# A change to a kernel

A Trainium2 kernel in Tile. Each change is traced through the code before it is run; then its result is given, and at the end why.

## The inputs

From the reference program:

~~~python
D_MODEL = 2048
BATCH = 1
SEQ = 512
DEPTH = 1
MIX_WIDTH = D_MODEL
ATTN_WIDTH = MIX_WIDTH // 2
SSM_WIDTH = MIX_WIDTH - ATTN_WIDTH
ATTN_HEAD_DIM = 128
ATTN_HEADS = ATTN_WIDTH // ATTN_HEAD_DIM
MOBA_BLOCK = 256
MOBA_TOPK = 3
Q_CHUNK = 32
SSM_HEAD_DIM = 64
SSM_HEADS = SSM_WIDTH // SSM_HEAD_DIM
SSM_GROUPS = 2
SSM_HEADS_PER_GROUP = SSM_HEADS // SSM_GROUPS
SSM_STATE = 128
SSM_CONV = 4
SSD_CHUNK = 128
XBC_WIDTH = SSM_WIDTH + 2 * SSM_GROUPS * SSM_STATE
IN_COLS = 3 * ATTN_WIDTH + SSM_WIDTH + XBC_WIDTH + SSM_HEADS
SPLIT_POINTS = (ATTN_WIDTH, 2 * ATTN_WIDTH, 3 * ATTN_WIDTH,
                3 * ATTN_WIDTH + SSM_WIDTH, 3 * ATTN_WIDTH + SSM_WIDTH + XBC_WIDTH)
D_FF = 5632
FFN_CONV = 3
EPS = 1e-6
kernel_name = "hymba_moba_ssd_convglu"
_drawn_inputs = setup_inputs
def setup_inputs(seed: int = 0) -> dict:
    key = jax.random.key(seed)
    ks = jax.random.split(key, 17)
    def nrm(k, shape, scale):
        return jax.random.normal(k, shape, jnp.float32) * scale
    x = nrm(ks[0], (BATCH, SEQ, D_MODEL), 1.0)
    norm1_w = 1.0 + nrm(ks[1], (DEPTH, D_MODEL), 0.02)
    w_in = nrm(ks[2], (DEPTH, D_MODEL, IN_COLS), D_MODEL ** -0.5)
    q_norm_w = 1.0 + nrm(ks[3], (DEPTH, ATTN_HEAD_DIM), 0.02)
    k_norm_w = 1.0 + nrm(ks[4], (DEPTH, ATTN_HEAD_DIM), 0.02)
    ssm_conv_w = nrm(ks[5], (DEPTH, SSM_CONV, XBC_WIDTH), SSM_CONV ** -0.5)
    ssm_conv_b = nrm(ks[6], (DEPTH, XBC_WIDTH), 0.02)
    dt0 = jnp.exp(jax.random.uniform(ks[7], (DEPTH, SSM_HEADS), jnp.float32,
                                     minval=math.log(1e-3), maxval=math.log(1e-1)))
    dt_bias = dt0 + jnp.log(-jnp.expm1(-dt0))
    a_log = jnp.log(jax.random.uniform(ks[8], (DEPTH, SSM_HEADS), jnp.float32, minval=1.0, maxval=16.0))
    d_skip = 1.0 + nrm(ks[9], (DEPTH, SSM_HEADS), 0.1)
    ssm_norm_w = 1.0 + nrm(ks[10], (DEPTH, SSM_WIDTH), 0.02)
    w_out = nrm(ks[11], (DEPTH, MIX_WIDTH, D_MODEL), MIX_WIDTH ** -0.5)
    norm2_w = 1.0 + nrm(ks[12], (DEPTH, D_MODEL), 0.02)
    w_up = nrm(ks[13], (DEPTH, D_MODEL, 2 * D_FF), D_MODEL ** -0.5)
    ffn_conv_w = nrm(ks[14], (DEPTH, FFN_CONV, 2 * D_FF), FFN_CONV ** -0.5)
    ffn_conv_b = nrm(ks[15], (DEPTH, 2 * D_FF), 0.02)
    w_down = nrm(ks[16], (DEPTH, D_FF, D_MODEL), D_FF ** -0.5)
    return {"x": x, "norm1_w": norm1_w, "w_in": w_in, "q_norm_w": q_norm_w, "k_norm_w": k_norm_w,
            "ssm_conv_w": ssm_conv_w, "ssm_conv_b": ssm_conv_b, "dt_bias": dt_bias, "a_log": a_log,
            "d_skip": d_skip, "ssm_norm_w": ssm_norm_w, "w_out": w_out, "norm2_w": norm2_w,
            "w_up": w_up, "ffn_conv_w": ffn_conv_w, "ffn_conv_b": ffn_conv_b, "w_down": w_down}
def setup_inputs(seed=0):
    import zlib
    import numpy as np
    out = dict(_drawn_inputs(seed))
    spreads = {}
    factors = {'norm1_w': 2.95,
     'q_norm_w': 8.0,
     'k_norm_w': 8.0,
     'ssm_conv_b': 3.015,
     'ssm_norm_w': 4.67,
     'norm2_w': 4.558,
     'ffn_conv_b': 4.542,
     'd_skip': 24.324}
    for name, (base, spread) in spreads.items():
        noise = np.random.default_rng([zlib.crc32(name.encode()), seed]).standard_normal(out[name].shape)
        drawn = base * np.exp(spread * noise) if base else spread * noise
        out[name] = __import__('jax').numpy.asarray(drawn.astype(out[name].dtype))
    for name, factor in factors.items():
        out[name] = (out[name] * factor).astype(out[name].dtype)
    return out
~~~

## The kernel

This version passes the check below. Parts that the changes do not touch are left out, as marked.

~~~python
import math
from contextlib import ExitStack
import concourse.bass as bass
import concourse.tile as tile
from concourse import mybir
from concourse._compat import with_exitstack
import concourse._compat as _compat
def _warn_once_fixed(msg, *args, **kwargs):
    kwargs.pop("level", None)
    pass
_compat.warn_once_per_call_stack = _warn_once_fixed
_compat.log.warn_once_per_call_stack = _warn_once_fixed
try:
    import concourse.bass as _b
    _b.log.warn_once_per_call_stack = _warn_once_fixed
except Exception:
    pass
F32 = mybir.dt.float32
F32R = mybir.dt.float32r
BF = mybir.dt.bfloat16
AF = mybir.ActivationFunctionType
OP = mybir.AluOpType
AX = mybir.AxisListType
D = 2048
S = 512
NK = D // 128
DH = 128
NH = 8
FF = 5632
NF = FF // 128
EPS = 1e-6
NEG = -1e30
# ... lines 33 to 37 left out
NPC = _n
_PC["fcw"], _PC["fcb"], NPF = 0, 264, 352
OT = [x for j in range(8) for x in (j, j + 8)]
PASSES = [(0, 7), (7, 8), (15, 7)]
KT1, KT3, K11, KT2, K21, K22, KT4 = range(7)
PLACE = [4, 5, 0, 6, 2, 3, 7]
KIND = {"P5": KT1, "P7": KT3, "P1": K11, "P6": KT2, "P2": K21, "P3": K22, "P4": KT4}
def plan():
    L = []
    def fm(c0):
        L.extend(("fm", c0, h) for h in range(2))
    XB = 4096
    L.extend(("wide", XB, k) for k in range(0, NK, 2))
    fm(XB + 1024), fm(XB + 1280)
    L.extend(("z0", h, k) for h in range(2) for k in range(0, NK, 2))
    def pair(p):
        h = 2 * p
        fm(h * DH), fm(1024 + h * DH), fm(h * DH + DH)
        L.extend(("v", p, k) for k in range(0, NK, 4))
        fm(1024 + h * DH + DH)
    pair(0), pair(1)
    for i in range(4):
        fm(XB + 512 + i * 128)
    fm(XB + 1024 + 128), fm(XB + 1280 + 128)
    L.extend(("wide", 3072 + 512, k) for k in range(0, NK, 2))
    pair(2), pair(3)
    return L
OK_ORDER = list(range(8, 16)) + list(range(8))
def layout(x, norm1_w, w_in, q_norm_w, k_norm_w, ssm_conv_w, ssm_conv_b, dt_bias, a_log,
           d_skip, ssm_norm_w, w_out, norm2_w, w_up, ffn_conv_w, ffn_conv_b, w_down):
    import numpy as np
    c = np.ascontiguousarray
    xT = c(x[0].T.reshape(NK, 128, S))
    W = w_in[0].reshape(NK, 128, -1)
    def pack(blk):
        return blk.transpose(1, 0, 2).reshape(128, -1)
    wi, wz = [], []
    for kind, a, k in plan():
        if kind == "fm":
            wi.append(pack(W[k * 8:k * 8 + 8, :, a:a + 128]))
        elif kind == "wide":
            wi.append(pack(W[k:k + 2, :, a:a + 512]))
        elif kind == "v":
            wi.append(pack(W[k:k + 4, :, 2048 + a * 256:2048 + a * 256 + 256]))
        else:
            blk = W[k:k + 2]
            if a == 0:
                blk = np.concatenate([blk[:, :, 3072:3072 + 248], blk[:, :, 5632:5648]], axis=2)
            else:
                blk = blk[:, :, 3072 + 248:3072 + 512]
            wz.append(pack(blk))
    wi, wz = c(np.stack(wi)), c(np.stack(wz))
    Wo = w_out[0].reshape(NK, 128, NK, 128)
    first = [np.concatenate([Wo[OK_ORDER[k:k + 2], :, t] for t in OT[:4]], axis=2) for k in range(0, NK, 2)]
    wo = c(np.stack([pack(f) for f in first]
                    + [pack(Wo[OK_ORDER[k:k + 8], :, t]) for t in OT[4:] for k in (0, 8)]))
    Wu = w_up[0].reshape(2, 8, 128, 2, FF // 128, 128)
    wu = c(Wu.transpose(4, 3, 0, 2, 1, 5).reshape(-1, 128, 1024))
    Wd = w_down[0].reshape(NF // 2, 2, 128, NK // 2, 2, 128)
    wds = [Wd[f:f + n].transpose(3, 4, 1, 2, 0, 5).reshape(NK // 2, 4, 128, n * 128) for f, n in PASSES]
    pp = np.zeros((128, NPC), x.dtype)
    pf = np.zeros((128, NPF), x.dtype)
    def put(name, arr, pp=pp):
        pp[:, _PC[name]:_PC[name] + arr.shape[1]] = arr
# ... lines 102 to 113 left out
class Paced:
    def __init__(self, eng, key, clk):
        self.eng, self.key, self.clk = eng, key, clk
# ... lines 117 to 133 left out
    def __getattr__(self, name):
        fn = getattr(self.eng, name)
        def call(out, *args, **kw):
            c = self.clk
            t = c[self.key]
            if c["last"][0] != self.key and self.key != "pe":
                t = max(t, c["last"][1])
            c[self.key] = t + self.cost(name, out, args)
            c["last"] = (self.key, c[self.key])
            return fn(out, *args, **kw)
        return call
@with_exitstack
def body(ctx, tc, xT, wi, wz, wo, wu, wd0, wd1, wd2, pp, pf, outT, dbg={}):
    nc = tc.nc
    clk = {"pe": 0.0, "act": 0.0, "dve": 0.0, "pool": 0.0, "last": ("pe", 0.0)}
    V, A_, T, G = (Paced(e, k, clk) for e, k in
                   ((nc.vector, "dve"), (nc.scalar, "act"), (nc.tensor, "pe"), (nc.gpsimd, "pool")))
    spaces = iter(range(100))
    consts = ctx.enter_context(tc.tile_pool(name="consts", bufs=1))
    pstack = ExitStack()
    psum = pstack.enter_context(tc.tile_pool(name="psum", bufs=4, space=bass.MemoryType.PSUM))
    dram = ctx.enter_context(tc.tile_pool(name="scratch", bufs=1, space=bass.MemoryType.DRAM))
    ab, cw, work, pre = ExitStack(), ExitStack(), ExitStack(), ExitStack()
    wpool = ab.enter_context(tc.tile_pool(name="w", bufs=3))
    def space(pool, n):
        pool.tile([128, n // 4], F32, name="space%d" % next(spaces), bufs=1)
    abp = ab.enter_context(tc.tile_pool(name="ab", bufs=1))
    cpool = cw.enter_context(tc.tile_pool(name="c", bufs=1, side="right"))
    wk = work.enter_context(tc.tile_pool(name="work", bufs=1, side="right"))
    ctx.enter_context(tc.manual_schedule())
    def acc_tile():
        return psum.tile([128, 512], F32, name="acc", bufs=5)
    def sm_tile():
        return psum.tile([128, 512], F32, name="sm", bufs=3)
    RW = 1024
    WT, BEHIND_256 = 640, 112
    BEHIND = 2.5
    pieces = []
    raw_q = []
    state = {"dma": 0, "split": 0}
    def add_chunk(src, width, cuts, uses):
        ci = len(raw_q)
        raw_q.append((src, width))
        o = 0
        for w, u in zip(cuts, uses):
            pieces.append((ci, o, w, u))
            o += w
    raws, his, ready = {}, {}, {}
    def issue_dma(upto):
        while state["dma"] <= min(upto, len(raw_q) - 1):
            ci = state["dma"]
            src, width = raw_q[ci]
            r = wpool.tile([128, RW], F32, name="raw")
            if ci == 0:
                nc.sync.dma_start(r[:, :512], src[:, :512])
                nc.sync.dma_start(r[:, 512:width], src[:, 512:])
            else:
                nc.sync.dma_start(r[:, :width], src)
            raws[ci] = r
            state["dma"] += 1
    def issue_split(upto):
        while state["split"] <= min(upto, len(pieces) - 1):
# ... lines 196 to 199 left out
            h = wpool.tile([128, WT], F32R, name="hi")[:, c:c + w]
            l = wpool.tile([128, WT], F32R, name="lo")[:, c:c + w]
            src = raws[ci][:, o:o + w]
            clk["last"] = ("pe", clk["pe"])
            A_.activation(h, src, AF.Copy)
            V.tensor_tensor(l, src, h.bitcast(F32), op=OP.subtract)
            his[i] = (h, l)
            ready[i] = clk["dve"]
            state["split"] += 1
    def dump(n, ap):
        if n in dbg:
            nc.sync.dma_start(dbg[n], ap)
    A = [abp.tile([128, S], F32R, name=f"A{k}") for k in range(NK)]
    B = [abp.tile([128, S], F32R, name=f"B{k}") for k in range(NK)]
    C = [cpool.tile([128, S], F32, name=f"C{k}") for k in range(NK)]
    par = consts.tile([128, NPC], F32, name="par")
    identf = consts.tile([128, 128], F32, name="identf")
    identb = consts.tile([128, 128], BF, name="identb")
    tri = consts.tile([128, 128], F32, name="tri")
    ones = consts.tile([128, 128], F32, name="ones")
    maskb = consts.tile([128, 256], BF, name="maskb")
    rbc = consts.tile([128, S], F32, name="rbc")
    rstd = consts.tile([128, 4], F32, name="rstd")
    epsms = consts.tile([128, 4], F32, name="epsms")
    nhalf = consts.tile([128, 8], F32, name="nhalf")
    ebase = consts.tile([128, 1], F32, name="ebase")
    ea_log = consts.tile([128, 16], F32, name="ea_log")
    def pc(name, i=0, n=1):
        o = _PC[name] + i
        return (p2["par"] if name[0] == "f" else par)[:, o:o + n]
    def make_consts():
# ... lines 231 to 235 left out
        G.affine_select(tri, tri, pattern=[[1, 128]], base=0, channel_multiplier=-1,
                        compare_op=OP.is_ge, fill=0.0)
        G.affine_select(identf, identf, pattern=[[1, 128]], base=0, channel_multiplier=-1,
                        compare_op=OP.is_equal, fill=0.0)
# ... lines 240 to 242 left out
        V.memset(maskb[:, 128:], NEG)
    def stat_mm(ssq, p=None):
        p = sm_tile() if p is None else p
        for t in range(4):
            T.matmul(p[:, t:t + 1], ssq[:, t * 128:(t + 1) * 128], ones[:, 0:1], start=True, stop=True)
        V.tensor_scalar(rstd, p[:, 0:4], 1.0 / D, EPS, op0=OP.mult, op1=OP.add)
    def stat_bc(p=None):
        p = sm_tile() if p is None else p
        for t in range(4):
            T.transpose(p[:, t * 128:(t + 1) * 128], rstd[:, t:t + 1].to_broadcast([128, 128]), identf)
        A_.activation(rbc, p, AF.Copy)
    def g_norm1(ssq):
        yield
        stat_mm(ssq)
        V.tensor_scalar(epsms, rstd, EPS, None, op0=OP.mult)
        G.tensor_tensor(rstd, rstd, nhalf[:, 0:4], op=OP.pow)
        G.tensor_tensor(ea_log, ebase.to_broadcast([128, 16]), pc("alog", 0, 16), op=OP.pow)
        yield
        stat_bc()
        st["n1"] = True
    def tmp():
        return wk.tile([128, 516], F32, name="t", bufs=5)
    u_t = wk.tile([128, 516], F32, name="u")
    st = {}
    gens = []
    def spawn(g, urgent=False):
        step([g, 0.0, urgent, 0])
    def step(e):
# ... lines 271 to 286 left out
        elif say == "later":
            e[2] = False
    def advance(force=False):
        for e in list(gens):
            e[3] += 1
            ready_ = clk["pe"] >= e[1]
            if force or (e[2] and (ready_ or e[3] > 1)) or \
                    (ready_ and max(clk["act"], clk["dve"]) < clk["pe"] + BEHIND):
                step(e)
    locks = set()
    def lock(n):
        while n in locks:
            yield
        locks.add(n)
    def ssm_group(g):
        return dict(xs=wk.tile([128, 4, 512], F32, name="xs"),
                    Bf=wk.tile([128, S], F32, name="Bf"), Bt=wk.tile([128, 4, 128], F32, name="Bt"),
                    Cf=wk.tile([128, S], F32, name="Cf"), sz=wk.tile([128, 4, 512], F32, name="sz"))
    def g_conv(acc, ci, sg, kind, fi):
        V.tensor_tensor(u_t[:, 3:515], acc, rbc, op=OP.mult)
        t = tmp()
# ... lines 308 to 326 left out
    dtr = wk.tile([128, 4, 16], F32, name="dtr")
    loga = wk.tile([128, 4, 16], F32, name="loga")
    def g_dt():
# ... lines 330 to 332 left out
        xde = wk.tile([128, 512], F32, name="xde")
        na, e, s, s2, q = (xde[:, i * 64:(i + 1) * 64] for i in range(5))
        V.scalar_tensor_tensor(na, d, -1.0, d, op0=OP.mult, op1=OP.min)
        G.tensor_tensor(e, ebase.to_broadcast([128, 64]), na, op=OP.pow)
        for _ in range(4):
            yield
        V.tensor_scalar(s, e, 2.0, None, op0=OP.add)
        V.reciprocal(s, s)
        V.tensor_tensor(s, e, s, op=OP.mult)
        V.tensor_tensor(s2, s, s, op=OP.mult)
# ... lines 343 to 345 left out
        V.scalar_tensor_tensor(q, q, 1.0, s, op0=OP.add, op1=OP.mult)
        V.tensor_scalar(d, d, 0.0, None, op0=OP.max)
        V.scalar_tensor_tensor(d, q, 2.0, d, op0=OP.mult, op1=OP.add)
# ... lines 349 to 351 left out
    def g_ssm(g, sg):
# ... lines 353 to 355 left out
        acs = wk.tile([128, 4, 8], F32, name="acs")
        ex = wk.tile([128, 3, 4, 8], F32, name="ex")
        la = wk.tile([128, 4, 8], F32, name="la")
# ... lines 359 to 367 left out
        V.tensor_tensor(fl(1), fl(2), fl(0), op=OP.subtract)
        A_.activation(ex, ex, AF.Exp)
        h = wk.tile([128, 512], F32, name="h")
        yield
        pr = sm_tile()
        T.transpose(pr[:32, :128], acs.rearrange("p a b -> p (a b)"), identf)
        row = wk.tile([32, 128], F32, name="row")
        V.tensor_copy(row, pr[:32, :128])
        drow = dram.tile([4, 8, 128], F32, name="drow%d" % g)
# ... lines 377 to 386 left out
        for c in range(4):
            cs = slice(c * 128, (c + 1) * 128)
            E = [wk.tile([128, 4, 128], F32, name="E", bufs=2) for _ in range(2)]
# ... lines 390 to 399 left out
            xdt = wk.tile([128, 512], F32, name="xdt")
            xde = wk.tile([128, 512], F32, name="xde")
# ... lines 402 to 412 left out
            y = wk.tile([128, 512], F32, name="y")
# ... lines 414 to 432 left out
            ss = wk.tile([128, 1], F32, name="ss", bufs=2)
# ... lines 434 to 446 left out
    def g_q(acc, hd):
        qh = wk.tile([128, S], F32R, name="qh", bufs=2)
        ql = wk.tile([128, S], F32R, name="ql", bufs=2)
        A_.activation(qh, acc, AF.Copy, scale=pc("qw"))
        V.scalar_tensor_tensor(ql, acc, pc("qw"), qh.bitcast(F32), op0=OP.mult, op1=OP.subtract)
        sq = tmp()[:, :S]
        A_.activation(sq, acc, AF.Square)
        hd["q"] = (qh, ql)
        yield "soon"
        scq = wk.tile([128, 4], F32, name="scq", bufs=3)
        p = sm_tile()
        for t in range(4):
            T.matmul(p[:, t:t + 1], sq[:, t * 128:(t + 1) * 128], ones[:, 0:1], start=True, stop=True)
        V.scalar_tensor_tensor(scq, p[:, 0:4], 1.0 / DH, epsms, op0=OP.mult, op1=OP.add)
        G.tensor_tensor(scq, scq, nhalf[:, 0:4], op=OP.pow)
        V.tensor_scalar(scq, scq, DH ** -0.5, None, op0=OP.mult)
        hd["scq"] = scq
    def g_head(acc, hd):
        kt = wk.tile([128, S], F32, name="kt")
        A_.activation(kt, acc, AF.Copy, scale=pc("kw"))
        sq = tmp()[:, :S]
        A_.activation(sq, acc, AF.Square)
        yield "soon"
        rk = wk.tile([128, 4], F32, name="rk", bufs=2)
        p = sm_tile()
        for t in range(4):
            T.matmul(p[:, t:t + 1], sq[:, t * 128:(t + 1) * 128], ones[:, 0:1], start=True, stop=True)
        V.scalar_tensor_tensor(rk, p[:, 0:4], 1.0 / DH, epsms, op0=OP.mult, op1=OP.add)
        G.tensor_tensor(rk, rk, nhalf[:, 0:4], op=OP.pow)
        yield "later"
        yield from lock("kh")
        p = sm_tile()
        for t in range(4):
            T.transpose(p[:, t * 128:(t + 1) * 128], rk[:, t:t + 1].to_broadcast([128, 128]), identf)
        kh = wk.tile([128, S], F32R, name="kh")
        kl = wk.tile([128, S], F32R, name="kl")
        V.tensor_tensor(kt, kt, p, op=OP.mult)
        A_.activation(kh, kt, AF.Copy)
        V.tensor_tensor(kl, kt, kh.bitcast(F32), op=OP.subtract)
        qh, ql = hd["q"]
        for half in range(2):
            yield
            w = 256 * (half + 1)
            nb_ = half + 1
            Pt = [wk.tile([128, 512], F32, name="P", bufs=2) for _ in range(nb_)]
            def pv(i):
                return Pt[i][:, :w] if half else Pt[0][:, i * 256:(i + 1) * 256]
            ps = [sm_tile() for _ in range(nb_)]
            def sv(i):
                return ps[i][:, :w] if half else ps[0][:, i * 256:(i + 1) * 256]
            mx = wk.tile([128, 2], F32, name="mx", bufs=2)
            sm = wk.tile([128, 2], F32, name="sum", bufs=2)
            nb = wk.tile([128, 2], F32, name="nb", bufs=2)
# ... lines 500 to 510 left out
            V.scalar_tensor_tensor(nb, mx, -1.0, hd["scq"][:, 2 * half:2 * half + 2], op0=OP.mult, op1=OP.mult)
# ... lines 512 to 518 left out
            if half:
                locks.discard("kh")
            yield
            yield from lock("PT")
            ph = wk.tile([128, 4, 256], F32R, name="PTh")
            pl = wk.tile([128, 4, 256], F32R, name="PTl")
            for b2 in range(nb_):
                p = sm_tile()
                for b in range(2):
                    for i in range(2):
                        T.transpose(p[:, b * 256 + i * 128:b * 256 + (i + 1) * 128],
                                    pv(i)[:, (2 * b2 + b) * 128:(2 * b2 + b + 1) * 128], identf)
                hv = ph[:, 2 * b2:2 * b2 + 2, :].rearrange("p a b -> p (a b)")
                A_.activation(hv, p, AF.Copy)
                V.tensor_tensor(pl[:, 2 * b2:2 * b2 + 2, :].rearrange("p a b -> p (a b)"), p,
                                hv.bitcast(F32), op=OP.subtract)
            yield
            while "v" not in hd["pair"]:
                yield
            vh, vl = hd["pair"]["v"]
            po = sm_tile()
            hc = slice((hd["i"] % 2) * 128, (hd["i"] % 2) * 128 + 128)
            nkb = 2 * nb_
            for b in range(nkb):
                T.matmul(po[:, :256], vh[:, b, hc], ph[:, b, :], start=b == 0, stop=False)
                T.matmul(po[:, :256], vh[:, b, hc], pl[:, b, :], start=False, stop=False)
                T.matmul(po[:, :256], vl[:, b, hc], ph[:, b, :], start=False, stop=b == nkb - 1)
            locks.discard("PT")
            A_.activation(C[hd["i"]][:, half * 256:(half + 1) * 256], po[:, :256], AF.Copy)
        st["head%d" % hd["i"]] = True
    def mm3(out, ah, al, bh, bl, first, last):
        T.matmul(out, ah, bh, start=first, stop=False)
        T.matmul(out, ah, bl, start=False, stop=False)
        T.matmul(out, al, bh, start=False, stop=last)
    def fm_uses(R, k0, nks, nk_tot, box, done):
        uses = []
        for nk in nks:
            def use(h, l, k0=k0, nk=nk):
                if k0 == 0:
                    box["acc"] = acc_tile()
                for kk in range(nk):
                    k = k0 + kk
                    rh, rl = R(k)
                    mm3(box["acc"], h[:, kk * 128:(kk + 1) * 128], l[:, kk * 128:(kk + 1) * 128], rh, rl,
                        k == 0, k == nk_tot - 1)
                if k0 + nk == nk_tot:
                    done(box["acc"])
            uses.append(use)
            k0 += nk
        return uses
    def wide_use(R, k, box, done, pre=None):
        def use(h, l):
            if pre is not None:
                pre(k)
            if k == 0:
                box["acc"] = [acc_tile() for _ in range(4)]
            rh, rl = R(k)
            for t in range(4):
                ts_ = slice(t * 128, (t + 1) * 128)
                mm3(box["acc"][t], h[:, ts_], l[:, ts_], rh, rl, k == 0, k == NK - 1)
                if k == NK - 1:
                    done(t, box["acc"][t])
        return use
    def tok_use(k0, nk, cols, box, done):
        def use(h, l):
            if k0 == 0:
                box["acc"] = [acc_tile() for _ in range(4)]
            edge = k0 == 0 or k0 + nk == NK
            order = [(kk, t) for t in range(4) for kk in range(nk)] if edge else \
                    [(kk, t) for kk in range(nk) for t in range(4)]
            for kk, t in order:
                k = k0 + kk
                ts_ = slice(t * 128, (t + 1) * 128)
                cc = slice(kk * cols, (kk + 1) * cols)
                o = box["acc"][t][:, :cols]
                T.matmul(o, A[k][:, ts_], h[:, cc], start=k == 0, stop=False)
                T.matmul(o, A[k][:, ts_], l[:, cc], start=False, stop=False)
                T.matmul(o, B[k][:, ts_], h[:, cc], start=False, stop=k == NK - 1)
                if k == NK - 1:
                    done(t, box["acc"][t])
        use.at = BEHIND_256 if cols < 512 else 0
        return use
    XR = lambda k: (A[k], B[k])
    ssq_box = {}
    def load_x(k):
        t = tmp()[:, :S]
        nc.sync.dma_start(t, xT[k])
        ssq_box[k] = t
    def prep_x(k):
        t = ssq_box[k]
        A_.activation(A[k], t, AF.Copy, scale=pc("nw1", k))
        V.scalar_tensor_tensor(B[k], t, pc("nw1", k), A[k].bitcast(F32), op0=OP.mult, op1=OP.subtract)
    def sq_x(k):
        t = ssq_box.pop(k)
        if k == 0:
            ssq_box["s"] = wk.tile([128, S], F32, name="y")
            A_.activation(ssq_box["s"], t, AF.Square)
        else:
            A_.activation(t, t, AF.Square)
            V.tensor_tensor(ssq_box["s"], ssq_box["s"], t, op=OP.add)
    sgs = {}
    ii = [0, 0]
    def next_src(kind):
        j = 1 if kind == "z0" else 0
        src = (wz if j else wi)[ii[j]]
        ii[j] += 1
        return src
    def add_fm(done):
        box = {}
        for h in range(2):
            add_chunk(next_src("fm"), 1024, [512, 512], fm_uses(XR, 8 * h, [4, 4], NK, box, done))
    def conv_done(g, kind, ci, fi=0):
        def done(acc):
            if g not in sgs:
                sgs[g] = ssm_group(g)
            spawn(g_conv(acc, ci, sgs[g], kind, fi), True)
        return done
    def wide(done, srcs, R, pre=None, tok=False):
        box = {}
        for k in range(0, NK, 2):
            mk = (lambda kk: tok_use(kk, 1, 512, box, done)) if tok else \
                 (lambda kk: wide_use(R, kk, box, done, pre))
            add_chunk(srcs(k), 1024, [512, 512], [mk(k), mk(k + 1)])
    def first_pre(k):
        if k + 4 < NK:
            load_x(k + 4)
        if k + 3 < NK:
            prep_x(k + 3)
            sq_x(k + 3)
        if k == NK - 2:
            spawn(g_norm1(ssq_box["s"]), True)
    first_acc = {}
    def g_first():
        while "n1" not in st:
            yield
        for t in range(4):
            spawn(g_conv(first_acc[t], t, sgs[0], "xs", t), True)
            yield
            yield
    def done_first(t, acc):
        first_acc[t] = acc
        if t == 3:
            sgs[0] = ssm_group(0)
            spawn(g_first(), True)
# ... lines 663 to 665 left out
    def z0_done(half):
        def done(t, acc):
            sz = sgs[0]["sz"]
            if half == 0:
                V.scalar_tensor_tensor(dtr[:, t, :], acc[:, 248:264], rstd[:, t:t + 1], pc("dtb", 0, 16),
                                       op0=OP.mult, op1=OP.add)
                A_.activation(sz[:, t, 0:248], acc[:, 0:248], AF.Silu, scale=rstd[:, t:t + 1])
                if t == 3:
                    spawn(g_dt())
            else:
                A_.activation(sz[:, t, 248:512], acc[:, 0:264], AF.Silu, scale=rstd[:, t:t + 1])
                if t == 3:
                    st["sz0"] = True
                    spawn(g_ssm(0, sgs[0]))
        return done
    for half in range(2):
        box = {}
        for k in range(0, NK, 2):
            add_chunk(next_src("z0"), 528, [528], [tok_use(k, 2, 264, box, z0_done(half))])
    def add_pair(p):
        pr = {}
        hds = [{"i": 2 * p + i, "pair": pr} for i in range(2)]
        add_fm(lambda acc: spawn(g_q(acc, hds[0])))
        add_fm(lambda acc: spawn(g_head(acc, hds[0])))
        add_fm(lambda acc: spawn(g_q(acc, hds[1])))
        box, vb = {}, {}
        def v_done(t, acc):
            if t == 0:
                vb["v"] = (wk.tile([128, 4, 256], F32R, name="vh"), wk.tile([128, 4, 256], F32R, name="vl"))
            vh, vl = vb["v"]
            A_.activation(vh[:, t, :], acc[:, :256], AF.Copy, scale=rstd[:, t:t + 1])
            V.scalar_tensor_tensor(vl[:, t, :], acc[:, :256], rstd[:, t:t + 1], vh[:, t, :].bitcast(F32),
                                   op0=OP.mult, op1=OP.subtract)
            if t == 3:
                pr["v"] = vb["v"]
        for k in range(0, NK, 4):
            add_chunk(next_src("v"), 1024, [512, 512],
                      [tok_use(k, 2, 256, box, v_done), tok_use(k + 2, 2, 256, box, v_done)])
        add_fm(lambda acc: spawn(g_head(acc, hds[1])))
    add_pair(0)
    add_pair(1)
    for i in range(4):
        add_fm(conv_done(1, "xs", 4 + i, i))
    add_fm(conv_done(1, "Bf", 9))
    add_fm(conv_done(1, "Cf", 11))
    def z1_done(t, acc):
        A_.activation(sgs[1]["sz"][:, t, :], acc, AF.Silu, scale=rstd[:, t:t + 1])
        if t == 3:
            st["sz1"] = True
            spawn(g_ssm(1, sgs[1]))
    wide(z1_done, lambda k: next_src("wide"), XR, tok=True)
    add_pair(2)
    add_pair(3)
    def split_mix(i):
        k = OK_ORDER[i]
        name = "ssm%d" % ((k - 8) // 4) if k >= 8 else "head%d" % k
        while name not in st:
            advance(True)
        dump("mix%d" % k, C[k])
        A_.activation(A[i], C[k], AF.Copy)
        V.tensor_tensor(B[i], C[k], A[i].bitcast(F32), op=OP.subtract)
    p2 = {}
    def phase2():
        while gens:
            advance(True)
        work.close()
        cw.close()
        p2["cmb"] = ctx.enter_context(tc.tile_pool(name="cmb", bufs=1, side="right"))
        p2["kinds"] = [None] * 7
        for t in (KT1, KT3, K11, KT2, K21):
            p2["kinds"][t] = cmb_tile(t)
        p2["pool"] = work.enter_context(tc.tile_pool(name="work2", bufs=1, side="right"))
        p2["pre"] = pre.enter_context(tc.tile_pool(name="pre", bufs=1, side="right"))
        p2["ssq"] = rbc
    def cmb_tile(t):
        pool = p2["cmb"] if t < K22 else p2["cmbl"]
        return pool.tile([128, 2, 8, 256], F32R, name="cmb%d" % t)
    x2d = [dram.tile([128, 2, S], F32, name="x2d%d" % j) for j in range(NK // 2)]
    xd = dram.tile([128, 8, 2, 256], F32, name="xd")
    xin = {}
    def load_xin(i):
        xin[i] = p2["pool"].tile([128, S], F32, name="xin", bufs=4)
        nc.sync.dma_start(xin[i], xT[OT[i]])
    def sums(E, g, part=None):
        if part != 1:
            E.tensor_tensor(g[:, 4:6, :], g[:, 1:4:2, :], g[:, 0:2, :], op=OP.subtract)
        if part != 0:
            E.tensor_tensor(g[:, 6, :], g[:, 3, :], g[:, 4, :], op=OP.subtract)
            E.tensor_tensor(g[:, 7, :], g[:, 2, :], g[:, 6, :], op=OP.subtract)
    def square(t, i):
        if i == 0:
            A_.activation(p2["ssq"], t, AF.Square)
        else:
            q = p2["pool"].tile([128, S], F32, name="sq")
            A_.activation(q, t, AF.Square)
            V.tensor_tensor(p2["ssq"], p2["ssq"], q, op=OP.add)
    def g_x2(acc, i):
        if "pool" not in p2:
            phase2()
            for n in range(4):
                load_xin(n)
        j = OT[i]
        t = xin.pop(i)
        V.tensor_tensor(t, acc, t, op=OP.add)
        if i % 2 == 0:
            p2["g%d" % (i // 2)] = p2["pool"].tile([128, 8, 256], F32, name="gx", bufs=2)
# ... lines 772 to 774 left out
        o = 2 * (i % 2)
        A_.activation(g[:, o:o + 2, :].rearrange("p a b -> p (a b)"), t, AF.Copy, scale=pc("nw2", j))
        nc.sync.dma_start(x2d[j // 2][:, j % 2], t)
        def kind(k):
            o = p2["kinds"][k][:, :, i // 2, :]
            A_.activation(o[:, 0], g[:, PLACE[k], :], AF.Copy)
            V.tensor_tensor(o[:, 1], g[:, PLACE[k], :], o[:, 0].bitcast(F32), op=OP.subtract)
        yield
        if i % 2 == 0:
            kind(K11)
            V.tensor_tensor(g[:, 4, :], g[:, 1, :], g[:, 0, :], op=OP.subtract)
            kind(KT1)
# ... lines 787 to 799 left out
        if i == NK - 1:
            q = box["ps"].tile([128, 512], F32, name="y")
# ... lines 802 to 809 left out
    MR = lambda k: (A[k], B[k])
# ... lines 811 to 813 left out
        box = {}
# ... lines 815 to 818 left out
    def early_split(x, src):
        h, l = (p2["pre"].tile([128, 1024], F32R, name=n + x) for n in ("hi", "lo"))
        A_.activation(h, src, AF.Copy)
        V.tensor_tensor(l, src, h.bitcast(F32), op=OP.subtract)
        pre_op[x] = (h, l)
    def early_sum():
        pre_op["s"] = p2["pre"].tile([128, 1024], F32, name="sum0")
        space(p2["pre"], 448)
        V.tensor_tensor(pre_op["s"], raws[n_raw + 1], raws[n_raw + 2], op=OP.add)
    n_raw, n_piece = len(raw_q), len(pieces)
    raw_q.extend((wu[b], 1024) for b in (0, 2, 3))
# ... lines 830 to 836 left out
    warm = psum.tile([128, 512], F32, name="acc", bufs=5)
    for _ in range(10):
# ... lines 839 to 850 left out
    for i in range(NF):
        blocks.append([wu[4 * i + b] for b in range(4)])
    for p in range(len(PASSES)):
        for m in range(NK // 2):
            blocks.append([(wd0, wd1, wd2)[p][m][b] for b in range(4)])
    SUMMED = [x for x in range(NF - 4, NF + 24) if x < NF or (x - NF) % 8 < 4 or (x - NF) % 8 > 5]
    s1d, s1t = {}, {}
    def presum(i):
        for q, g in enumerate(SUMMED):
            w = blocks[g][2].shape[-1]
            if i == 14 + 7 * q:
                s1t[g] = wk.tile([128, 1024], F32, name="s1t", bufs=2)
                nc.sync.dma_start(s1t[g][:, :w], blocks[g][2])
            elif i == 17 + 7 * q:
                nc.gpsimd.dma_start(s1t[g][:, :w], blocks[g][3], accum_op=OP.add)
            elif i == 21 + 7 * q:
                s1d[g] = dram.tile([128, w], F32, name="s1d%d" % g)
                nc.sync.dma_start(s1d[g], s1t.pop(g)[:, :w])
    mix_at = {}
    for j in range(NK):
        mix_at.setdefault(j - (3 if j < 14 else 2), []).append(j)
    for i, (ci, o, w, use) in enumerate(pieces):
        issue_dma(ci + 3)
# ... lines 874 to 890 left out
    ve, se, pe, po, sy = nc.vector, nc.scalar, nc.tensor, nc.gpsimd, nc.sync
    lp = ctx.enter_context(tc.tile_pool(name="w2", bufs=1, reuse_waits="tile"))
    p2["cmbl"] = lp
    def side_tile(pool, shape, name, bufs=1):
        return pool.tile([128] + shape, F32, name=name, bufs=bufs)
# ... lines 896 to 898 left out
        groups.append(dict(ph="up", i=i, n=8, kinds=up_kinds))
# ... lines 900 to 908 left out
    def put(gi, *names):
        for x in names:
            if 0 <= gi < len(groups):
                pos[gi, x] = len(items)
                items.append((gi, x))
    ENTRY = "P5x P3o P1x P4o P6x P5y P2x P1y P7x P6y P2y P3x P7y P4x P3y"
    CYCLE = "P5x P4o P1x P5y P6x P1y P2x P6y P7x P2y P3x P7y P4x P3y"
    EXIT = "P5x P4o P1x P5y P6x P1y P7x P6y P3x P2x P4x P7y P2y"
    LAST = "P5x P3o P1x P4o P6x P5y P2x P1y P7x P6y P3x P7y P4x P3y P2y P4y"
    ORDER = {NF - 2: ENTRY, NF: CYCLE, NF + 2: EXIT, NF + 6: ENTRY, NF + 8: CYCLE, NF + 10: EXIT,
# ... lines 919 to 928 left out
    raw, chain, parts = {}, {0: pre_op["s"]}, {0: pre_op["P1"]}
    cols = lambda gi: groups[gi]["n"] * 128
    def load(gi, name):
        if name == "21":
            r = lp.tile([128, 1024], F32, name="rawb", bufs=2)
        else:
            r = lp.tile([128, 1024], F32, name="rawa", bufs=4)
        sy.dma_start(r[:, :cols(gi)], groups[gi]["src"][name[:2]])
        raw[gi, name] = r
    def load_s1(gi):
        load(gi, "s1")
        chain[gi] = raw.pop((gi, "s1"))
    def add(gi, name):
# ... lines 942 to 946 left out
        if name == "s1":
            chain[gi] = box["ps"].tile([128, 1024], F32, name="s", bufs=2)
# ... lines 949 to 955 left out
        if name == "s2":
            if gi in s1d:
                chain[gi] = box["ps"].tile([128, 1024], F32, name="s", bufs=2)
# ... lines 959 to 961 left out
    SOURCE = {"P1": "11", "P2": "12", "P4": "22b", "P7": "21"}
    def split(k):
        if k >= len(items):
            return
        gi, x = items[k]
        n = cols(gi)
        src = raw[gi, SOURCE[x]] if x in SOURCE else chain[gi]
        h = lp.tile([128, 1024], F32R, name="hi2", bufs=3)
        se.activation(h[:, :n], src[:, :n], AF.Copy)
        parts[k] = (h, src)
    def split_lo(k):
        if k >= len(items):
            return
        n = cols(items[k][0])
        h, src = parts[k]
        l = lp.tile([128, 1024], F32R, name="lo2", bufs=2)
        ve.tensor_tensor(l[:, :n], src[:, :n], h[:, :n].bitcast(F32), op=OP.subtract)
        parts[k] = (h, l)
    events, after = {}, {}
    def at(slot, fn, *args, where=events):
        where.setdefault(slot, []).append(lambda: fn(*args))
# ... lines 983 to 1012 left out
    gd = [dram.tile([128, n, 8, 256], F32, name="gd%d" % p) for p, (f, n) in enumerate(PASSES)]
    lds = []
    b_list = []
    def b_load(k):
        if k >= len(b_list):
            return
        p, t, h = b_list[k]
        m = PASSES[p][1] - 4 if h else 4
        if k < 2:
            ld = side_tile(lp, [4, 256], "acc_s", 2)
        else:
            ld = side_tile(box["pool"], [4, 256], "ld", box["depth"])
        sy.dma_start(ld[:, :m, :], gd[p][:, 4 * h:4 * h + m, PLACE[t], :])
        lds.append(ld)
    def b_split(k):
        p, t, h = b_list[k]
        ph = [g for g in groups if g["ph"] == "down" and g["p"] == p][0]["kinds"]
        m = PASSES[p][1] - 4 if h else 4
        if h == 0:
            ph[t] = cmb_tile(t)
        ld = lds.pop(0)
        hi, lo = (ph[t][:, x, 4 * h:4 * h + m, :] for x in range(2))
        se.activation(hi, ld[:, :m, :], AF.Copy)
        ve.tensor_tensor(lo, ld[:, :m, :], hi.bitcast(F32), op=OP.subtract)
        if t == K22 and h:
            twin(ph, PASSES[p][1])
    def down_pool():
        up_stack.close()
        box["pool"] = ctx.enter_context(tc.tile_pool(name="down", bufs=1, side="right", reuse_waits="tile"))
        box["depth"] = 5
# ... lines 1043 to 1045 left out
        slots = [7, 8, 10, 11, 12, 14, 15, 16, 18, 19, 20, 22, 23, 25]
# ... lines 1047 to 1055 left out
    def twin(kinds, n):
        box["twin"] = lp.tile([128, 8, 256], F32R, name="twin")
        A_.activation(box["twin"][:, :n, :], kinds[K22][:, 0, :n, :].bitcast(F32), AF.Copy)
    x_ld = []
    def x_load(n):
        if n < 4:
            x_ld.append(side_tile(box["pool"], [4, 256], "ld", 3) if n else side_tile(lp, [4, 256], "acc_s", 2))
            sy.dma_start(x_ld[n], xd[:, 4 * (n % 2):4 * (n % 2) + 4, n // 2, :])
# ... lines 1064 to 1076 left out
    for n, slot in enumerate((3, 4, 5, 6)):
        at(slot, x_split, n)
    box = {}
    DEPOSIT = lambda g: g["p"] < 2 or g["m"] < 3
# ... lines 1081 to 1124 left out
        def conv(u, ci, name, n):
            if n == 0:
                tt[name] = side_tile(pool, [S], name)
                se.activation(tt[name], u[:, 2:514], AF.Identity, bias=pc("fcb", ci), scale=pc("fcw", ci * 3 + 2))
            ve.scalar_tensor_tensor(tt[name], u[:, n:n + S], pc("fcw", ci * 3 + n), tt[name],
                                    op0=OP.mult, op1=OP.add)
        def val0():
            conv(uv, NF + i, "tv", 0)
            se.activation(tt["tg"], tt["tg"], AF.Silu)
        def last():
            if i % 2 == 0:
                box["gt"] = side_tile(pool, [8, 256], "gt")
            o = 2 * (i % 2)
            ve.tensor_tensor(box["gt"][:, o:o + 2, :].rearrange("p a b -> p (a b)"), tt["tg"], tt["tv"], op=OP.mult)
        def t_sums(n):
            sums(ve, box["gt"], n)
            if n:
                pr = i // 2
                p = max(q for q in range(3) if PASSES[q][0] <= pr)
                at(t0 + (11 if i < NF - 1 else 10), sy.dma_start, gd[p][:, pr - PASSES[p][0]], box["gt"])
# ... lines 1145 to 1152 left out
    def down_acc(gi):
        g = groups[gi]
        m, p = g["m"], g["p"]
        if gi < NF + 5 and gi != NF + 2:
            a = g["acc"] = side_tile(lp, [2, S], "acc_s", 2)
        elif gi == NF + 2:
            a = g["acc"] = side_tile(box["pool"], [2, S], "ld", 3)
        else:
            a = g["acc"] = side_tile(box["pool"], [2, S], "acc", 4)
        if not DEPOSIT(g):
            sy.dma_start(a, x2d[m])
# ... lines 1164 to 1168 left out
    def start_up():
        pre.close()
        work.close()
        box["pool"] = up_stack.enter_context(tc.tile_pool(name="up", bufs=1, side="right", reuse_waits="tile"))
        box["depth"] = 3
        for n in ("ug0", "uv0", "ug1", "uv1"):
            box[n] = box["pool"].tile([128, 516], F32, name=n)
            ve.memset(box[n][:, 0:2], 0.0)
        x_load(1), x_load(2)
    at(4, lambda: stat_mm(p2["ssq"], box["ps"].tile([128, 512], F32, name="y")))
    at(5, lambda: G.tensor_tensor(rstd, rstd, nhalf[:, 0:4], op=OP.pow))
    at(6, lambda: stat_bc(box["ps"].tile([128, 512], F32, name="y")))
    def run(slot, where=events):
        for fn in where.pop(slot, ()):
            fn()
    def step_slot(slot):
        run(slot)
        if slot > 1:
            split_lo(slot + 2)
        run(slot, after)
        if slot > 0 and slot != 2:
            split(slot + 3)
    for n in range(2):
        po.memset(lp.tile([128, 1024], F32, name="rawa", bufs=4)[:, :1], 0.0)
    for name in ("12", "11", "21"):
        load(0, name)
    p2["s2"] = lp.tile([128, 1024], F32, name="acc_s", bufs=2)
    p2["par"] = lp.tile([128, NPF], F32, name="par2")
# ... lines 1197 to 1203 left out
    for _ in range(3):
        next(last)
    pstack.close()
    box["ps"] = ctx.enter_context(tc.tile_pool(name="psum2", bufs=2, space=bass.MemoryType.PSUM,
                                               reuse_waits="tile"))
    ve.memset(box["ps"].tile([128, 512], F32, name="x")[:, :1], 0.0)
    for slot in range(min(events), 0):
# ... lines 1211 to 1217 left out
    for k, (gi, x) in enumerate(items):
        g = groups[gi]
        if x == "P5" and gi or k == 0:
            g["X"] = box["ps"].tile([128, 512], F32, name="x")
        if x == "P2":
            g["Y"] = box["ps"].tile([128, 512], F32, name="y")
# ... lines 1224 to 1261 left out
    for slot in sorted(events):
        run(slot)
_DRAM = ["xT", "wi", "wz", "wo", "wu", "wd0", "wd1", "wd2", "pp", "pf"]
def kernel(**inputs):
# ... lines 1266 to 1271 left out
    args = [nc.dram_tensor(n, arrays[n].shape, mybir.dt.from_np(arrays[n].dtype), kind="ExternalInput").ap()
            for n in _DRAM]
    args.append(nc.dram_tensor("outT", (NK, 128, S), F32, kind="ExternalOutput").ap())
# ... lines 1275 to 1280 left out
~~~

## The check

Each version is built for the chip and then run in the instruction-level simulator with its race detector on. The run must end, and the outputs must be finite and agree with the reference within bounds. A version can fail by a data race, a semaphore race, a deadlock, NaN or inf, wrong values, a read of memory that it has not written, or a refusal by the build. The simulator fills memory that was never written with NaN and refuses most reads of bytes that still belong to an earlier tile. Tile gives a tile its slot at its first write; tiles of one tag take their slots in the order in which the code first writes them, while other ready work may be reordered; a deadlock over slots is found when the kernel is built. The race detector takes semaphore waits and drains, with what follows from them, as order. Queue order serves between TensorE's matmuls and transposes, except in the row-tile case below; on another engine it does not order a compute instruction's write after an earlier compute instruction's read, whatever the distance. It also counts as data races, when nothing orders them, two engines on one PSUM bank and 32-partition quadrant, reads included; two matmuls from different row tiles of one tiling mode into one bank and quadrant; and two Pool instructions in which different Q7 cores both read or both write the same 16 partitions, the cores being counted from each operand's start partition. A wait on an engine's compute instruction covers its earlier compute instructions. Most reads of SBUF or PSUM bytes last written under another tensor's name are refused, padding included.

## Change 1, to the kernel above

~~~diff
--- before.py
+++ after.py
@@ -52,9 +52,8 @@
     L.extend(("z0", h, k) for h in range(2) for k in range(0, NK, 2))
     def pair(p):
         h = 2 * p
-        fm(h * DH), fm(1024 + h * DH), fm(h * DH + DH)
-        L.extend(("v", p, k) for k in range(0, NK, 4))
-        fm(1024 + h * DH + DH)
+        L.extend(("kv", p, k) for k in range(0, NK, 2))
+        fm(h * DH), fm(h * DH + DH)
     pair(0), pair(1)
     for i in range(4):
         fm(XB + 512 + i * 128)
@@ -77,8 +76,8 @@
             wi.append(pack(W[k * 8:k * 8 + 8, :, a:a + 128]))
         elif kind == "wide":
             wi.append(pack(W[k:k + 2, :, a:a + 512]))
-        elif kind == "v":
-            wi.append(pack(W[k:k + 4, :, 2048 + a * 256:2048 + a * 256 + 256]))
+        elif kind == "kv":
+            wi.append(pack(np.concatenate([W[k:k + 2, :, o + a * 256:o + a * 256 + 256] for o in (1024, 2048)], axis=2)))
         else:
             blk = W[k:k + 2]
             if a == 0:
@@ -211,7 +210,8 @@
             nc.sync.dma_start(dbg[n], ap)
     A = [abp.tile([128, S], F32R, name=f"A{k}") for k in range(NK)]
     B = [abp.tile([128, S], F32R, name=f"B{k}") for k in range(NK)]
-    C = [cpool.tile([128, S], F32, name=f"C{k}") for k in range(NK)]
+    C = [cpool.tile([128, S], F32R if 4 <= k < 8 else F32, name=f"C{k}") for k in range(NK)]
+    first_v, C[4:8] = C[4:8], [None] * 4
     par = consts.tile([128, NPC], F32, name="par")
     identf = consts.tile([128, 128], F32, name="identf")
     identb = consts.tile([128, 128], BF, name="identb")
@@ -461,28 +461,31 @@
         G.tensor_tensor(scq, scq, nhalf[:, 0:4], op=OP.pow)
         V.tensor_scalar(scq, scq, DH ** -0.5, None, op0=OP.mult)
         hd["scq"] = scq
-    def g_head(acc, hd):
-        kt = wk.tile([128, S], F32, name="kt")
-        A_.activation(kt, acc, AF.Copy, scale=pc("kw"))
-        sq = tmp()[:, :S]
-        A_.activation(sq, acc, AF.Square)
+    def g_keys(pr):
+        ss = pr["ss"]
+        V.scalar_tensor_tensor(ss, ss, 1.0 / DH, epsms[:, None, :].to_broadcast([128, 2, 4]), op0=OP.mult, op1=OP.add)
         yield "soon"
-        rk = wk.tile([128, 4], F32, name="rk", bufs=2)
+        G.tensor_tensor(ss.rearrange("p a b -> p (a b)"), ss.rearrange("p a b -> p (a b)"), nhalf, op=OP.pow)
+        pr["rk"] = True
+    def g_head(hd):
+        pr, i = hd["pair"], hd["i"] % 2
+        while "rk" not in pr:
+            yield
+        yield from lock("kh")
+        if C[hd["i"]] is None:
+            C[hd["i"]] = cpool.tile([128, S], F32, name="C%d" % hd["i"])
+        k = pr["k"][:, :, i * 128:(i + 1) * 128]
+        V.tensor_tensor(k, k, pr["ss"][:, i, :, None].to_broadcast([128, 4, 128]), op=OP.mult)
+        yield
         p = sm_tile()
         for t in range(4):
-            T.matmul(p[:, t:t + 1], sq[:, t * 128:(t + 1) * 128], ones[:, 0:1], start=True, stop=True)
-        V.scalar_tensor_tensor(rk, p[:, 0:4], 1.0 / DH, epsms, op0=OP.mult, op1=OP.add)
-        G.tensor_tensor(rk, rk, nhalf[:, 0:4], op=OP.pow)
-        yield "later"
-        yield from lock("kh")
-        p = sm_tile()
-        for t in range(4):
-            T.transpose(p[:, t * 128:(t + 1) * 128], rk[:, t:t + 1].to_broadcast([128, 128]), identf)
+            T.transpose(p[:, t * 128:(t + 1) * 128], k[:, t, :], identf)
         kh = wk.tile([128, S], F32R, name="kh")
         kl = wk.tile([128, S], F32R, name="kl")
-        V.tensor_tensor(kt, kt, p, op=OP.mult)
-        A_.activation(kh, kt, AF.Copy)
-        V.tensor_tensor(kl, kt, kh.bitcast(F32), op=OP.subtract)
+        A_.activation(kh, p, AF.Copy, scale=pc("kw"))
+        V.scalar_tensor_tensor(kl, p, pc("kw"), kh.bitcast(F32), op0=OP.mult, op1=OP.subtract)
+        while "scq" not in hd:
+            yield
         qh, ql = hd["q"]
         for half in range(2):
             yield
@@ -533,16 +536,14 @@
                 V.tensor_tensor(pl[:, 2 * b2:2 * b2 + 2, :].rearrange("p a b -> p (a b)"), p,
                                 hv.bitcast(F32), op=OP.subtract)
             yield
-            while "v" not in hd["pair"]:
-                yield
-            vh, vl = hd["pair"]["v"]
+            vh, vl = pr["v"]
             po = sm_tile()
             hc = slice((hd["i"] % 2) * 128, (hd["i"] % 2) * 128 + 128)
             nkb = 2 * nb_
             for b in range(nkb):
-                T.matmul(po[:, :256], vh[:, b, hc], ph[:, b, :], start=b == 0, stop=False)
-                T.matmul(po[:, :256], vh[:, b, hc], pl[:, b, :], start=False, stop=False)
-                T.matmul(po[:, :256], vl[:, b, hc], ph[:, b, :], start=False, stop=b == nkb - 1)
+                T.matmul(po[:, :256], vh[b][:, hc], ph[:, b, :], start=b == 0, stop=False)
+                T.matmul(po[:, :256], vh[b][:, hc], pl[:, b, :], start=False, stop=False)
+                T.matmul(po[:, :256], vl[b][:, hc], ph[:, b, :], start=False, stop=b == nkb - 1)
             locks.discard("PT")
             A_.activation(C[hd["i"]][:, half * 256:(half + 1) * 256], po[:, :256], AF.Copy)
         st["head%d" % hd["i"]] = True
@@ -682,26 +683,39 @@
         box = {}
         for k in range(0, NK, 2):
             add_chunk(next_src("z0"), 528, [528], [tok_use(k, 2, 264, box, z0_done(half))])
+    def v_home(p):
+        if p == 0:
+            x = [first_v[t // 2][:, t % 2 * 256:t % 2 * 256 + 256] for t in range(8)]
+            return x[:4], x[4:]
+        if p == 3:
+            x = [wk.tile([128, 1024], F32R, name="s1t", bufs=2) for _ in range(2)]
+            return [[y[:, t * 256:(t + 1) * 256] for t in range(4)] for y in x]
+        x = [wk.tile([128, 4, 256], F32R, name=n) for n in ("vh", "vl")]
+        return [[y[:, t, :] for t in range(4)] for y in x]
     def add_pair(p):
         pr = {}
         hds = [{"i": 2 * p + i, "pair": pr} for i in range(2)]
-        add_fm(lambda acc: spawn(g_q(acc, hds[0])))
-        add_fm(lambda acc: spawn(g_head(acc, hds[0])))
-        add_fm(lambda acc: spawn(g_q(acc, hds[1])))
-        box, vb = {}, {}
-        def v_done(t, acc):
+        def kv_done(t, acc):
             if t == 0:
-                vb["v"] = (wk.tile([128, 4, 256], F32R, name="vh"), wk.tile([128, 4, 256], F32R, name="vl"))
-            vh, vl = vb["v"]
-            A_.activation(vh[:, t, :], acc[:, :256], AF.Copy, scale=rstd[:, t:t + 1])
-            V.scalar_tensor_tensor(vl[:, t, :], acc[:, :256], rstd[:, t:t + 1], vh[:, t, :].bitcast(F32),
+                pr["v"] = v_home(p)
+                pr["k"] = wk.tile([128, 4, 256], F32, name="kt")
+                pr["ss"] = wk.tile([128, 2, 4], F32, name="rk", bufs=2)
+            vh, vl = (x[t] for x in pr["v"])
+            A_.activation(vh, acc[:, 256:], AF.Copy, scale=rstd[:, t:t + 1])
+            V.tensor_copy(pr["k"][:, t, :], acc[:, :256])
+            V.scalar_tensor_tensor(vl, acc[:, 256:], rstd[:, t:t + 1], vh.bitcast(F32),
                                    op0=OP.mult, op1=OP.subtract)
+            q = tmp()
+            for i in range(2):
+                A_.activation(q[:, i * 128:(i + 1) * 128], acc[:, i * 128:(i + 1) * 128], AF.Square,
+                              accum_out=pr["ss"][:, i, t:t + 1])
             if t == 3:
-                pr["v"] = vb["v"]
-        for k in range(0, NK, 4):
-            add_chunk(next_src("v"), 1024, [512, 512],
-                      [tok_use(k, 2, 256, box, v_done), tok_use(k + 2, 2, 256, box, v_done)])
-        add_fm(lambda acc: spawn(g_head(acc, hds[1])))
+                spawn(g_keys(pr), True)
+                for hd in hds:
+                    spawn(g_head(hd))
+        wide(kv_done, lambda k: next_src("wide"), XR, tok=True)
+        for hd in hds:
+            add_fm(lambda acc, hd=hd: spawn(g_q(acc, hd)))
     add_pair(0)
     add_pair(1)
     for i in range(4):
@@ -765,6 +779,8 @@
             for n in range(4):
                 load_xin(n)
         j = OT[i]
+        while i not in xin:
+            yield
         t = xin.pop(i)
         V.tensor_tensor(t, acc, t, op=OP.add)
         if i % 2 == 0:
@@ -858,12 +874,12 @@
     def presum(i):
         for q, g in enumerate(SUMMED):
             w = blocks[g][2].shape[-1]
-            if i == 14 + 7 * q:
+            if i == 14 + 7 * q - q // 2:
                 s1t[g] = wk.tile([128, 1024], F32, name="s1t", bufs=2)
                 nc.sync.dma_start(s1t[g][:, :w], blocks[g][2])
-            elif i == 17 + 7 * q:
+            elif i == 17 + 7 * q - q // 2:
                 nc.gpsimd.dma_start(s1t[g][:, :w], blocks[g][3], accum_op=OP.add)
-            elif i == 21 + 7 * q:
+            elif i == 21 + 7 * q - q // 2:
                 s1d[g] = dram.tile([128, w], F32, name="s1d%d" % g)
                 nc.sync.dma_start(s1d[g], s1t.pop(g)[:, :w])
     mix_at = {}
~~~

### Trace

1. The hunks in order.
   - `plan`: a pair becomes eight "kv" chunks plus two `fm` calls.
   - `layout`: a kv chunk packs 256 K columns beside 256 V columns for two k-tiles.
   - `C`: tiles 4 to 7 become F32R, are kept as `first_v`, and `C[4:8]` becomes None.
   - `g_head`: `g_keys` is new. Key norms now come from `pr["ss"]` (tag rk) and keys from `pr["k"]` (tag kt, now [128,4,256]), followed by transposes into an sm bank. C4 to C7 are recreated in `cpool`.
   - The PV matmuls index lists, `vh[b][:, hc]`.
   - `v_home` and `add_pair`: V lives in C4-7, in vh/vl, or in s1t. `kv_done` is new.
   - `g_x2`: yields until `xin` holds i.
   - `presum`: positions are shifted by `q // 2`.

2. Do the source indices still line up? The old pair had 6 fm chunks, 4 v chunks and 2 fm chunks, so 12. The new pair has 8 kv chunks and 2*2 fm chunks, also 12. `add_pair` calls `wide` first, then `add_fm` for hds[0] and hds[1]; the plan has kv, `fm(h*DH)`, `fm(h*DH+DH)`. Each kv block is [2,128,512], packed to 1024 columns and cut [512, 512]. `tok_use(kk,1,512)` reads `h[:, 0:512]`. In `acc`, columns 0:256 are K and 256:512 are V, as `kv_done` takes them. The lambda binds `hd=hd`. Closed.

3. PSUM. The kv acc tiles number 4 of 5, full [128,512] banks, each matmul of N=512. The z1 `wide` has the same form. One group per bank, `start=k == 0` to `stop=k == NK - 1`. In `kv_done` ACT reads acc, DVE copies it, DVE subtracts, and ACT squares it twice. These are two engines on one bank; Tile serializes any same-bank pair of two engines within one tile and the code adds no critical section. Closed.

4. Arithmetic of the key norm. Previously the ones-matmul put the sum over head dims of token t*128+p at `p[p, t]`. Now `accum_out=pr["ss"][:, i, t:t+1]` sums over the 128 free columns of head i with tokens on partitions, which is the same layout. All eight columns (i 0..1, t 0..3) are written by t == 3, before `spawn(g_keys(pr), True)`. `ss/DH + epsms` raised with `nhalf` ([128,8] against the flattened [128,8]) gives rk. The broadcasts are [128,2,4] and [128,4,128]. K is multiplied per token, transposed to [d, token], then scaled by `pc("kw")` per partition d. The product equals the old one. `kl` reads one PSUM tensor, a pointer scalar and one SBUF tensor, which is legal. In `g_keys` GpSimd touches SBUF only. The Trainium skill's PSUM page forbids it only PSUM.

5. V homes. For p=0, t 0..7 maps to C4 halves, C5 halves (vh), then C6 and C7 halves (vl). Each slice is 256 wide and disjoint. PV reads b 0..3 with `hc` 0:128 or 128:256, all written by the four `kv_done` calls. For p=1 and 2 the vh/vl tiles are [128,4,256]. For p=3 each s1t tile is 1024 wide, cut in four.

6. Are C4-7 reused safely? Head 4 creates the new `C4` after `lock("kh")`; its first write is the final activation of a half, long after pair 0's PV reads. Both halves (0:256, 256:512) are written before `split_mix`, which waits for `head4` in `st`. The slot is the same size, and with both halves written first, no byte last written under the old name is read. Closed for heads 4 to 7 alike.

7. Is s1t free when pair 3 needs it? Pieces: wide 16, two fm 8 (24), z0 16 (40), pair 0 to 64, pair 1 to 88, six fm to 112, z1 to 128, pair 2 to 152, pair 3 to 176. The last kv piece of pair 3 is 167. `SUMMED` has 4 + 18 = 22 entries, q up to 21. The last store was at 21+147=168; now it is 168-10=158. So all 22 tiles are popped by 158, before `v_home(3)` at 167. Spacing is 7 or 6, so q+2 starts 13 pieces after q, while q's store is 7 after its start. Two slots suffice. Different q matching one i are independent iterations, so no event is skipped. Closed.

8. Can the generators lock up in the trace? Head 0 takes `kh` and may hold it while `"scq" not in hd`. That key is set by `g_q`, which takes no lock. Head 1 waits for kh; if head 1 took it first, its own g_q still arrives four pieces later. `rk` is set by `g_keys`, which also takes no lock. No cycle. `split_mix` and `phase2` force-advance only after all g_q of pair 3 are spawned, or wait on ssm names that need neither. `hd["q"]` is set before `scq`.

9. Slot order of the single-buffer kt. Pair 1's `V.tensor_copy(pr["k"]...)` first writes kt at piece 63; heads 0 and 1 must have traced their transposes by then. Head 0's scq arrives after piece 59-16=43+... This needs correcting: pair 0 kv is 40..55, fm 56..63, and pair 1's kv ends at 79. Head 0's q is done at 59, head 1's at 63, so the window before kt is rewritten at 79 is 16 to 20 pieces. Head 0 needs roughly eight to ten steps before `locks.discard("kh")`, and head 1 two more for its multiply and transposes. That fits at one step per piece. Pacing depends on `step` and `cost`, which are left out. Pairs 2 and 3 have the same gap (147/151 to 167), with `g_ssm(1)` alongside. If the transposes came late, the result would be a slot cycle at build. The printed lines show room, not a failure.

10. The other tags. qh/ql bufs=2: hd2's q comes at 83, 24 pieces after hd0's. The old gap was 24 as well, from piece 4 to 28 of the pair. vh/vl: pair 1 ends at 88 and pair 2 rewrites at 143. rk bufs=2 serves consecutive pairs. `tmp` in `kv_done` is written and never read, so its slots free at once.

11. Space. kt grows by 2048 bytes; rk goes from 16 to 32 bytes, within the same 32-byte padding; vh/vl and s1t do not grow. Visible sums: A, B, C 98304; w 27648; consts about 5150; work about 94400 after the change. That is about 225500 bytes, against 229376 physical, and it needs almost all of it. `par`'s width and the tiles of left-out lines are missing, and the kernel evidently is not held to the 208 KiB figure, as it already exceeds that. The total cannot be formed; a refusal over 2 KiB stays possible.

12. `g_x2`. The first runs `phase2` from `spawn`, then loads 0..3, so `i in xin` for those. A later one waits for a load made in the left-out part of an earlier generator, which does not depend on it. The wait is only a yield before `xin.pop(i)`. Its acc stays held, but older ones can still step. Closed on printed lines.

13. Weighing. Data, indices and homes all check. The remaining risks are the kt slot order under unseen pacing (D) and 2 KiB of space (H). The riskiest new access is pair 3's V in the s1t slots, closed by `i == 21 + 7 * q - q // 2` ending at 158, before 167. The forecast is a pass.

Verdict before the run: it passes the check (chance of passing: 73 in 100).

### Result

The version passed the check.

## Why change 1 passed

A near version deadlocked:

~~~text
DeadlockException: Deadlock detected!
Tile vh_2469 (needed by I-2473, InstActivation from kernel.py::142) is waiting for a slot of tag 'vh' (without tag= or offset=, a tile's tag is its name) of pool 'work' (bufs=1); all of that tag's slots are held by vh_1689.
Tile raw_2548 (needed by I-2549, InstDMACopy from kernel.py::190) is waiting for a slot of tag 'raw' (without tag= or offset=, a tile's tag is its name) of pool 'w' (bufs=3); all of that tag's slots are held by raw_2343, raw_2432, raw_2511.
If the tiles on a line above must be live at the same time, raise bufs= for their tag or give some of them another tag.
  line 1279, in kernel: with _tile.TileContext(nc) as tc:
~~~

From that version to this one:

~~~diff
--- before.py
+++ after.py
@@ -211,5 +211,6 @@
     A = [abp.tile([128, S], F32R, name=f"A{k}") for k in range(NK)]
     B = [abp.tile([128, S], F32R, name=f"B{k}") for k in range(NK)]
-    C = [cpool.tile([128, S], F32, name=f"C{k}") for k in range(NK)]
+    C = [cpool.tile([128, S], F32R if 4 <= k < 8 else F32, name=f"C{k}") for k in range(NK)]
+    first_v, C[4:8] = C[4:8], [None] * 4
     par = consts.tile([128, NPC], F32, name="par")
     identf = consts.tile([128, 128], F32, name="identf")
@@ -472,4 +473,6 @@
             yield
         yield from lock("kh")
+        if C[hd["i"]] is None:
+            C[hd["i"]] = cpool.tile([128, S], F32, name="C%d" % hd["i"])
         k = pr["k"][:, :, i * 128:(i + 1) * 128]
         V.tensor_tensor(k, k, pr["ss"][:, i, :, None].to_broadcast([128, 4, 128]), op=OP.mult)
@@ -539,7 +542,7 @@
             nkb = 2 * nb_
             for b in range(nkb):
-                T.matmul(po[:, :256], vh[:, b, hc], ph[:, b, :], start=b == 0, stop=False)
-                T.matmul(po[:, :256], vh[:, b, hc], pl[:, b, :], start=False, stop=False)
-                T.matmul(po[:, :256], vl[:, b, hc], ph[:, b, :], start=False, stop=b == nkb - 1)
+                T.matmul(po[:, :256], vh[b][:, hc], ph[:, b, :], start=b == 0, stop=False)
+                T.matmul(po[:, :256], vh[b][:, hc], pl[:, b, :], start=False, stop=False)
+                T.matmul(po[:, :256], vl[b][:, hc], ph[:, b, :], start=False, stop=b == nkb - 1)
             locks.discard("PT")
             A_.activation(C[hd["i"]][:, half * 256:(half + 1) * 256], po[:, :256], AF.Copy)
@@ -681,4 +684,13 @@
         for k in range(0, NK, 2):
             add_chunk(next_src("z0"), 528, [528], [tok_use(k, 2, 264, box, z0_done(half))])
+    def v_home(p):
+        if p == 0:
+            x = [first_v[t // 2][:, t % 2 * 256:t % 2 * 256 + 256] for t in range(8)]
+            return x[:4], x[4:]
+        if p == 3:
+            x = [wk.tile([128, 1024], F32R, name="s1t", bufs=2) for _ in range(2)]
+            return [[y[:, t * 256:(t + 1) * 256] for t in range(4)] for y in x]
+        x = [wk.tile([128, 4, 256], F32R, name=n) for n in ("vh", "vl")]
+        return [[y[:, t, :] for t in range(4)] for y in x]
     def add_pair(p):
         pr = {}
@@ -686,11 +698,11 @@
         def kv_done(t, acc):
             if t == 0:
-                pr["v"] = (wk.tile([128, 4, 256], F32R, name="vh"), wk.tile([128, 4, 256], F32R, name="vl"))
+                pr["v"] = v_home(p)
                 pr["k"] = wk.tile([128, 4, 256], F32, name="kt")
                 pr["ss"] = wk.tile([128, 2, 4], F32, name="rk", bufs=2)
-            vh, vl = pr["v"]
-            A_.activation(vh[:, t, :], acc[:, 256:], AF.Copy, scale=rstd[:, t:t + 1])
+            vh, vl = (x[t] for x in pr["v"])
+            A_.activation(vh, acc[:, 256:], AF.Copy, scale=rstd[:, t:t + 1])
             V.tensor_copy(pr["k"][:, t, :], acc[:, :256])
-            V.scalar_tensor_tensor(vl[:, t, :], acc[:, 256:], rstd[:, t:t + 1], vh[:, t, :].bitcast(F32),
+            V.scalar_tensor_tensor(vl, acc[:, 256:], rstd[:, t:t + 1], vh.bitcast(F32),
                                    op0=OP.mult, op1=OP.subtract)
             q = tmp()
@@ -863,10 +875,10 @@
         for q, g in enumerate(SUMMED):
             w = blocks[g][2].shape[-1]
-            if i == 14 + 7 * q:
+            if i == 14 + 7 * q - q // 2:
                 s1t[g] = wk.tile([128, 1024], F32, name="s1t", bufs=2)
                 nc.sync.dma_start(s1t[g][:, :w], blocks[g][2])
-            elif i == 17 + 7 * q:
+            elif i == 17 + 7 * q - q // 2:
                 nc.gpsimd.dma_start(s1t[g][:, :w], blocks[g][3], accum_op=OP.add)
-            elif i == 21 + 7 * q:
+            elif i == 21 + 7 * q - q // 2:
                 s1d[g] = dram.tile([128, w], F32, name="s1d%d" % g)
                 nc.sync.dma_start(s1d[g], s1t.pop(g)[:, :w])
~~~

The tightest place is the life of V across neighbouring pairs. Counting pieces, `kv_done` first writes V at 55, 79, 143 and 167. A head reads V last in its `po` matmuls. Head 1's query ends only at 63, so pair 1's write comes 16 pieces later.

The near version had one slot each for `vh` and `vl` in every pair. Its message shows an activation needing vh_2469 while vh_1689 holds the slot. The pair is not named. Counting at least 12 matmuls and two split operations per piece, plus 192 extra in `z0`, the ids likely fit pairs 0 and 1. The splits that would free `raw` likely queue behind that activation, hence the second line.

`v_home` removes the wait. Pair 0 uses `first_v`, pairs 1 and 2 use `vh`/`vl` 64 pieces apart, and pair 3 uses `s1t`. `C[hd["i"]] = cpool.tile(...)` takes C4 to C7 back only in heads 4 to 7. `- q // 2` puts the last presum store at 158, before 167; the old spacing gave 168 (not run in this combination). Rule, from the message and the check's slot rule: a single-slot tag's next first write waits for all uses of the earlier tile. `kt` also has one slot, but its last reads are the key transposes, well before the last PV reads.

On a chip. No chip run of this version is shown, and a pass in the simulator leaves that open.

The trace in hindsight. The forecast was right. Steps 5, 6, 7 and 10 decided it: separate homes, C4 to C7 taken back late, 158 before 167, and `vh` reused only by pair 2 at 143. They did not ask why pairs 0 and 1 may not share `vh`.

Step 9 is false in "first writes kt at piece 63": it is 79, as the step later says. Its "59-16=43+" is also wrong: head 0's query ends at 59.

Step 11 is false in "consts about 5150": the printed tiles without `par` sum to 4544 bytes, so the visible total is about 224,900.

Steps 8, 9 and 12 rested partly on left-out stepping and load lines, and step 7 on the unseen call of `presum`. The pass settles the `kt` order, the space doubt and the `xin` wait.

To carry over. When a change moves a pair's V production ahead of its queries, count for each single-slot tag from the last read of one pair to the first write of the next. Where tiles borrow slots of another tag, check that the lender's last use is traced before the borrower's first write.
